# A change to a kernel

A Trainium2 kernel in Tile for eight cores. Each change is traced through the code before it is run; then its result is given, and at the end why.

## The inputs

From the reference program:

~~~python
D_MODEL = 1024
BATCH = 1
SEQ = 2048
DEPTH = 2
CHUNK = 64
N_MIXERS = 2
N_ATTN_LAYERS = (DEPTH + 1) // 2
N_RNN_LAYERS = DEPTH // 2
ATTN_HEADS = 16
ATTN_HEAD_DIM = D_MODEL // ATTN_HEADS
ATTN_WIDTH = ATTN_HEADS * ATTN_HEAD_DIM
Q_BLOCK = 128
RNN_WIDTH = D_MODEL
RNN_BLOCK_WIDTH = 256
RNN_BLOCKS = RNN_WIDTH // RNN_BLOCK_WIDTH
CONV_WIDTH = 4
LRU_C = 8.0
DEEPNORM_ALPHA = (2.0 * DEPTH) ** 0.25
DEEPNORM_BETA = (8.0 * DEPTH) ** -0.25
LN_EPS = 1e-5
kernel_name = "fox_rglru_deepnorm_hybrid"
_drawn_inputs = setup_float32
def setup_float32(seed: int = 0) -> dict:
    key = jax.random.key(0)
    ks = jax.random.split(key, 16)
    nA, nR = N_ATTN_LAYERS, N_RNN_LAYERS
    f32 = jnp.float32
    x = jax.random.normal(ks[0], (BATCH, SEQ, D_MODEL), f32)
    ln_g = 1.0 + 0.02 * jax.random.normal(ks[1], (DEPTH, D_MODEL), f32)
    ln_b = 0.02 * jax.random.normal(ks[2], (DEPTH, D_MODEL), f32)
    attn_w_in = jax.random.normal(ks[3], (nA, D_MODEL, 4 * ATTN_WIDTH + ATTN_HEADS), f32) * D_MODEL ** -0.5
    attn_b_f = jax.random.uniform(ks[4], (nA, ATTN_HEADS), f32, 1.0, 4.0)
    attn_w_out = jax.random.normal(ks[5], (nA, ATTN_WIDTH, D_MODEL), f32) * (ATTN_WIDTH ** -0.5 * DEEPNORM_BETA)
    rnn_w_in = jax.random.normal(ks[6], (nR, D_MODEL, 2 * RNN_WIDTH), f32) * D_MODEL ** -0.5
    rnn_conv_w = jax.random.normal(ks[7], (nR, CONV_WIDTH, RNN_WIDTH), f32) * CONV_WIDTH ** -0.5
    rnn_conv_b = 0.02 * jax.random.normal(ks[8], (nR, RNN_WIDTH), f32)
    rnn_w_a = jax.random.normal(ks[9], (nR, RNN_BLOCKS, RNN_BLOCK_WIDTH, RNN_BLOCK_WIDTH), f32) * RNN_BLOCK_WIDTH ** -0.5
    rnn_b_a = 0.02 * jax.random.normal(ks[10], (nR, RNN_WIDTH), f32)
    rnn_w_i = jax.random.normal(ks[11], (nR, RNN_BLOCKS, RNN_BLOCK_WIDTH, RNN_BLOCK_WIDTH), f32) * RNN_BLOCK_WIDTH ** -0.5
    rnn_b_i = 0.02 * jax.random.normal(ks[12], (nR, RNN_WIDTH), f32)
    a0 = jax.random.uniform(ks[13], (nR, RNN_WIDTH), f32, 0.9, 0.999)
    rnn_lambda = jnp.log(a0) - jnp.log1p(-a0)
    rnn_w_out = jax.random.normal(ks[14], (nR, RNN_WIDTH, D_MODEL), f32) * (RNN_WIDTH ** -0.5 * DEEPNORM_BETA)
    return {
        "x": x, "ln_g": ln_g, "ln_b": ln_b,
        "attn_w_in": attn_w_in, "attn_b_f": attn_b_f, "attn_w_out": attn_w_out,
        "rnn_w_in": rnn_w_in, "rnn_conv_w": rnn_conv_w, "rnn_conv_b": rnn_conv_b,
        "rnn_w_a": rnn_w_a, "rnn_b_a": rnn_b_a, "rnn_w_i": rnn_w_i, "rnn_b_i": rnn_b_i,
        "rnn_lambda": rnn_lambda, "rnn_w_out": rnn_w_out,
    }
def setup_float32(seed=0):
    import zlib
    import numpy as np
    out = dict(_drawn_inputs(seed))
    spreads = {}
    factors = {'rnn_conv_b': 5.87, 'rnn_b_a': 64.0, 'rnn_b_i': 55.859}
    for name, (base, spread) in spreads.items():
        noise = np.random.default_rng([zlib.crc32(name.encode()), seed]).standard_normal(out[name].shape)
        drawn = base * np.exp(spread * noise) if base else spread * noise
        out[name] = __import__('jax').numpy.asarray(drawn.astype(out[name].dtype))
    for name, factor in factors.items():
        out[name] = (out[name] * factor).astype(out[name].dtype)
    return out
def setup_inputs():
    return {k: jnp.asarray(v).astype(jnp.bfloat16) for k, v in setup_float32(0).items()}
~~~

## The kernel

This version passes the check below. Parts that the changes do not touch are left out, as marked.

~~~python
# ... lines 1 to 3 stand in the diff
ALU = mybir.AluOpType
AX = mybir.AxisListType
F32 = mybir.dt.float32
BF = mybir.dt.bfloat16
GROUPS = [list(range(8))]
# ... lines 9 to 14 stand in the diff
    nc = tc.nc
    pid = nc.partition_id()
    x = ins["x"][0]
    w_in = ins["attn_w_in"][0]
    out = outs[0][0]
    P = 128
    with (
        tc.sbuf_pool(name="const", bufs=1) as cp,
        tc.sbuf_pool(name="work", bufs=1) as wp,
        tc.sbuf_pool(name="pt", bufs=4) as ptp,
        tc.psum_pool(name="ps_s", bufs=3) as ps_s,
        tc.psum_pool(name="ps_o", bufs=2) as ps_o,
        tc.psum_pool(name="ps_m", bufs=3) as ps_m,
    ):
        blk, half = (pid & 6) >> 1, pid & 1
# ... lines 30 to 32 left out
        for q in range(2):
            (nc.sync, nc.scalar)[q].dma_start(
                out=xo2[q * 64:(q + 1) * 64], in_=xv[q, bass.ds(pid, 1)].rearrange("o s h d -> (o s) h d"))
        wqk = cp.tile([P, 2, 8, P], BF, name="wqk")
        wvg = cp.tile([P, 8, 258], BF, name="wvg")
        for c in range(2):
            (nc.sync, nc.scalar)[c].dma_start(
                out=wvg[:, :, c * P:(c + 1) * P],
                in_=w_in[:, bass.ds(pid * P + (c + 2) * 1024, P)].rearrange("(k p) e -> p k e", p=P))
        nc.scalar.dma_start(out=wvg[:, :, 256:258],
                            in_=w_in[:, bass.ds(pid * 2 + 4096, 2)].rearrange("(k p) e -> p k e", p=P))
        bfb = cp.tile([P, 2], BF, name="bfb")
        nc.scalar.dma_start(out=bfb[:], in_=ins["attn_b_f"][0:1, bass.ds(pid * 2, 2)].partition_broadcast(P))
        ident = cp.tile([P, P], BF, name="ident")
        nc.gpsimd.memset(ident[:], 0.0)
        nc.gpsimd.affine_select(out=ident[:], in_=ident[:], pattern=[[-1, P]], compare_op=ALU.not_equal,
                                fill=1.0, base=0, channel_multiplier=1)
        xto = wp.tile([P, 4, 8, 64], BF, name="xto", tag="xd")
        order = tc.manual_schedule(engines={mybir.EngineType.PE, mybir.EngineType.Pool})
        order.__enter__()
        for h in range(2):
            tp = ps_m.tile([P, 8, P], BF, name="tp", tag="m")
            for k in range(8):
                nc.tensor.transpose(tp[:, k, :], xo[h][:, k * P:(k + 1) * P], ident[:])
            for q in range(2):
                nc.vector.tensor_copy(out=xto[:, 2 * h + q], in_=tp[:, :, q * 64:(q + 1) * 64])
        xtb = [cp.tile([P, 2, 8, 512], BF, name=f"xt{p}") for p in range(2)]
# ... lines 60 to 122 stand in the diff
            d = eng.dma_start(out=out, in_=in_)
            tc.add_manual_dep(d.ins, sent[after].ins.name,
                              mybir.DependencyInfo(mybir.DependencyClass.Sync, mybir.DependencyReason.DATA),
# ... lines 126 to 131 stand in the diff
        wi = cp.tile([P, 2, 256], BF, name="wi")
        wo2 = cp.tile([P, 8, 1024], BF, name="wo2")
        gb = cp.tile([P, 4, 1024], BF, name="gb")
        wo1v = ins["attn_w_out"][0].rearrange("(k p) e -> p k e", p=P)
        wo2v = ins["rnn_w_out"][0].rearrange("(k p) e -> p k e", p=P)
        for i in range(4):
            later(wo1[:, i * 2:(i + 1) * 2], wo1v[:, i * 2:(i + 1) * 2])
        for i in range(2):
            later(wr[:, :, i * 256:(i + 1) * 256],
                  ins["rnn_w_in"][0, :, bass.ds(blk * 256 + i * 1024, 256)].rearrange("(k p) e -> p k e", p=P))
        for t, name in ((wa, "rnn_w_a"), (wi, "rnn_w_i")):
            later(t[:], ins[name][0, bass.ds(blk, 1)].rearrange("n (k p) d -> p (n k) d", p=P))
        for l in range(2):
            later(gb[:, 2 * l], ins["ln_g"][l:l + 1, :].partition_broadcast(P))
# ... lines 146 to 151 stand in the diff
        mxc = cp.tile([P, 2, 4], F32, name="mxc")
        zs, lss = [None] * 4, [None] * 4
        def project(c):
            s0 = c * 512
            z = zs[c] = wp.tile([P, 4, 2], F32, name=f"z{c}")
            for t in range(4):
                st = c * 4 + t
                pp = ps_m.tile([P, 512], F32, name="pp", tag="m")
                for k in range(8):
                    nc.tensor.matmul(pp[:, 0:258], lhsT=xt[c][:, k, t * P:(t + 1) * P], rhs=wvg[:, k],
                                     start=k == 0, stop=k == 7)
                nc.vector.tensor_copy(out=vaug[:, st, :, 0:64], in_=pp[:, 0:128].rearrange("p (h d) -> p h d", h=2))
                nc.scalar.copy(out=gate[:, st], in_=pp[:, 128:256])
                nc.vector.tensor_tensor(z[:, t], pp[:, 256:258], bfb[:], ALU.add)
                if t == 3:
                    az = wp.tile([P, 4, 2], F32, name="az")
                    nc.scalar.activation(az[:], z[:], ACT.Abs)
                    nc.scalar.activation(az[:], az[:], ACT.Exp, scale=-1.0)
                    nc.scalar.activation(az[:], az[:], ACT.Ln, bias=1.0)
                    ls = lss[c] = wp.tile([P, 4, 2], F32, name=f"ls{c}")
                    nc.vector.scalar_tensor_tensor(ls[:], z[:], 0.0, az[:], ALU.min, ALU.subtract)
# ... lines 173 to 175 left out
                    nc.vector.tensor_tensor(lo, ls[:], hi, ALU.subtract)
                yield
            for i, dst in ((0, qh), (1, kh)):
                pp = ps_m.tile([P, 512], F32, name="pp", tag="m")
                for k in range(8):
                    nc.tensor.matmul(pp[:], lhsT=wqk[:, i, k], rhs=xt[c][:, k], start=k == 0, stop=k == 7)
                sc = 0.125 if i == 0 else 1.0
                nc.vector.tensor_scalar(dst[0][0:64, s0:s0 + 512], pp[0:64, :], sc, None, ALU.mult)
                nc.scalar.mul(dst[1][64:128, s0:s0 + 512], pp[64:128, :], sc)
                yield
            gsl = gate[:, c * 4:(c + 1) * 4].rearrange("p a b -> p (a b)")
            th = wp.tile([P, 512], F32, name="th")
            nc.scalar.activation(th[:], gsl, ACT.Exp, scale=-1.0)
# ... lines 189 to 201 stand in the diff
                    nc.tensor.matmul(nps[:, i, t], lhsT=sq[:, i, t * P:(t + 1) * P], rhs=blk2[:],
                                     start=i + t == 0, stop=i == 1 and t == 3, skip_group_check=True)
            nc.vector.tensor_reduce(mxc[:, :, c], nps[:].rearrange("p a b c -> p a (b c)"), AX.X, ALU.max)
        def cumulate(c):
            ls, hi, lo = lss[c], lspp[:, 0, c * 4:(c + 1) * 4], lspp[:, 1, c * 4:(c + 1) * 4]
            if c < 3:
                nc.vector.tensor_reduce(run[c + 1][:], ls[:].rearrange("p a b -> p b a"), AX.X, ALU.add)
                if c > 0:
                    nc.vector.tensor_tensor(run[c + 1][:], run[c + 1][:], run[c][:], ALU.add)
                nc.vector.tensor_copy(out=runp[:, c + 1, 0], in_=run[c + 1][:])
                nc.vector.tensor_tensor(runp[:, c + 1, 1], run[c + 1][:], runp[:, c + 1, 0], ALU.subtract)
            cps = ps_m.tile([P, 4, 2], F32, name="cps", tag="m")
            cflat = cps[:].rearrange("p a b -> p (a b)")
            mms = [(cflat, ut, hi.rearrange("p a b -> p (a b)")), (cflat, ut, lo.rearrange("p a b -> p (a b)"))]
            for t in range(4):
                for i in range(2):
                    for u in range(t):
                        mms.append((cps[:, t], ones, lspp[:, i, c * 4 + u]))
                    if c > 0:
                        mms.append((cps[:, t], ones, runp[:, c, i]))
            for i, (o, l, r) in enumerate(mms):
                nc.tensor.matmul(o, lhsT=l[:], rhs=r, start=i == 0, stop=i == len(mms) - 1, skip_group_check=True)
            cum = wp.tile([P, 4, 2], F32, name="cum")
            nc.vector.tensor_copy(out=cum[:], in_=cps[:])
            r1 = wp.tile([P, 4, 2], F32, name="r1")
            cview = csrc[:].rearrange("p t (h b j) -> p t h b j", h=2, b=2)
            for piece in range(3):
                src = cum if piece == 0 else r1
                for h in range(2):
                    nc.vector.tensor_copy(out=cview[:, :, 1 - h, :, piece],
                                          in_=src[:, :, h].unsqueeze(2).to_broadcast([P, 4, 2]))
                if piece < 2:
                    for h in range(2):
                        nc.vector.tensor_tensor(r1[:, :, h], src[:, :, h], cview[:, :, 1 - h, 0, piece], ALU.subtract)
        def cum_rows(c):
            s0 = c * 512
            ctp = ps_m.tile([P, 4, P], BF, name="ctp", tag="m")
            for t in range(4):
                nc.tensor.transpose(ctp[:, t], csrc[:, t], ident[:])
            cf = ctp[:].rearrange("p a b -> p (a b)")
            for h in range(2):
# ... lines 243 to 249 stand in the diff
                i0 = max(0, j - 4 * c)
                q0, w = c * 512 + i0 * P, 512 - i0 * P
                s = ps_s.tile([P, 512], F32, name="s", tag="s")
                nc.tensor.matmul(s[:, 0:w], lhsT=kh[h][:, j * P:(j + 1) * P], rhs=qh[h][:, q0:q0 + w],
                                 start=True, stop=True)
                pt = ptp.tile([P, 512], BF, name="pt", tag="pt")
                nc.scalar.activation(pt[:, 0:w], s[:, 0:w], ACT.Exp)
                if j >= 4 * c:
                    nc.gpsimd.affine_select(out=pt[:, 0:P], in_=pt[:, 0:P], pattern=[[1, P]], compare_op=ALU.is_ge,
                                            fill=0.0, base=0, channel_multiplier=-1)
                pts[j] = pt, i0
            n = 0
            for j in range(2):
                weights(j)
            for j in range(nj):
                if j + 2 < nj:
                    weights(j + 2)
                pt, i0 = pts.pop(j)
                for i in range(i0, 4):
                    nc.tensor.matmul(po[:, i], lhsT=pt[:, (i - i0) * P:(i - i0 + 1) * P], rhs=vaug[:, j, h],
                                     start=n == 0, stop=j == nj - 1 and i == 3, skip_group_check=True)
                    n += 1
                yield
# ... lines 273 to 300 stand in the diff
            m = wp.tile([P, 4], F32, name="m")
            def scores(kc):
                s = ps_s.tile([P, 512], F32, name="s", tag="s")
                nc.tensor.matmul(s[:, 0:wid[kc]], lhsT=qh[h][:, qt * P:(qt + 1) * P],
                                 rhs=kh[h][:, kc * 512:kc * 512 + wid[kc]], start=True, stop=True)
                return s
            for kc in range(nch):
                s, w = scores(kc), wid[kc]
                if kc == nch - 1:
                    sm = wp.tile([P, 512], F32, name="th")
                    nc.vector.tensor_copy(out=sm[:, 0:w], in_=s[:, 0:w])
                    nc.gpsimd.affine_select(out=sm[:, w - P:w], in_=sm[:, w - P:w], pattern=[[-1, P]],
                                            compare_op=ALU.is_ge, fill=-3e38, base=0, channel_multiplier=1)
                    s = sm
                nc.vector.tensor_reduce(m[:, kc:kc + 1], s[:, 0:w], AX.X, ALU.max)
            nm = wp.tile([P, 1], F32, name="nm")
            nc.vector.tensor_reduce(nm[:], m[:, 0:nch], AX.X, ALU.max)
            nc.vector.tensor_scalar(nm[:], nm[:], -1.0, None, ALU.mult)
            po = ps_o.tile([P, 4, 65], F32, name="po", tag="o")
            for kc in range(nch):
                s, w = scores(kc), wid[kc]
                pq = ptp.tile([P, 512], BF, name="pt", tag="pt")
                nc.scalar.activation(pq[:, 0:w], s[:, 0:w], ACT.Exp, bias=nm[:])
                if kc == nch - 1:
                    nc.gpsimd.affine_select(out=pq[:, w - P:w], in_=pq[:, w - P:w], pattern=[[-1, P]],
                                            compare_op=ALU.is_ge, fill=0.0, base=0, channel_multiplier=1)
                tpq = ps_m.tile([P, 4, P], BF, name="tpq", tag="m")
                for i in range(w // P):
                    nc.tensor.transpose(tpq[:, i], pq[:, i * P:(i + 1) * P], ident[:])
                pqt = ptp.tile([P, 4, P], BF, name="pt", tag="pt")
                nc.vector.tensor_copy(out=pqt[:, 0:w // P], in_=tpq[:, 0:w // P])
                for i in range(w // P):
                    nc.tensor.matmul(po[:, 0], lhsT=pqt[:, i], rhs=vaug[:, kc * 4 + i, h],
                                     start=kc + i == 0, stop=kc * 4 + i == qt)
            rd = wp.tile([P, 1], F32, name="rdm")
            nc.vector.reciprocal(rd[:], po[:, 0, 64:65])
            nc.vector.scalar_tensor_tensor(og[:, qt, h * 64:(h + 1) * 64], po[:, 0, 0:64], rd[:],
                                           gate[:, qt, h * 64:(h + 1) * 64], ALU.mult, ALU.mult)
# ... lines 339 to 351 left out
        def exchange_o(g):
            pool, tag = ((ps_m, "m"), (ps_o, "o"))[g]
            ogt = wp.tile([P, 8, 2, 64], BF, name=f"ogt{g}")
            tp = pool.tile([P, 8, P], BF, name="tp", tag=tag)
            for r in range(8):
                nc.tensor.transpose(tp[:, r], og[:, g * 8 + r], ident[:])
            for q in range(2):
                nc.vector.tensor_copy(out=ogt[:, :, q],
                                      in_=tp[:, q * 4:(q + 1) * 4].rearrange("p a (b s) -> p (a b) s", s=64))
            gather(g, og_all[g][:].rearrange("p r c -> p (r c)"), ogt[:].rearrange("p r q s -> p (r q s)"),
                   ("rearrange", "R p (S c) -> S p (R c)"))
        def norm_stats(t, g):
            st = wp.tile([P, 2, 6], F32, name=f"st{g}")
            for i in range(2):
                nc.vector.bn_stats(st[:, i], t[:, i * 512:(i + 1) * 512])
            mv = wp.tile([P, 2], F32, name=f"mv{g}")
            nc.vector.bn_aggr(mv[:], st[:])
            rs = wp.tile([P, 1], F32, name=f"rs{g}")
            nc.vector.tensor_scalar(rs[:], mv[:, 1:2], EPS, None, ALU.add)
            nc.gpsimd.tensor_tensor(rs[:], rs[:], nhalf[:], ALU.pow)
            return mv, rs
        def layer2(g):
            pool, tag = ((ps_m, "m"), (ps_s, "s"))[g]
            def bank(name, shape=(P, 512), dt=F32):
                return pool.tile(list(shape), dt, name=name, tag=tag)
            if g == 0:
                fA, fB, fC, fD = (wp.tile([P, 2, 512], F32, name=f"f{i}")[:] for i in range(4))
            else:
                fA, fB, fC, fD = (t[:].bitcast(F32).rearrange("p (c s) -> p c s", c=2) for t in (*qh, *kh))
            t1 = wp.tile([P, 1024], F32, name=f"t1{g}", tag=f"t{g}")
            for i in range(2):
                ph = bank("ph")
                for k in range(8):
                    nc.tensor.matmul(ph[:], lhsT=og_all[g][:, k], rhs=wo1[:, k, i * 512:(i + 1) * 512],
                                     start=k == 0, stop=k == 7)
                    if k % 2 and i + k < 8:
                        yield
# ... lines 389 to 415 stand in the diff
            gs = wp.tile([P, 2, 512], BF, name=f"gs{g}")
            def inproj(ct):
                pu = bank("pu")
                for k in range(8):
                    nc.tensor.matmul(pu[:], lhsT=wr[:, k, ct * P:(ct + 1) * P], rhs=x1r[g][:, :, k],
                                     start=k == 0, stop=k == 7)
                    if k % 2:
                        yield
                return pu
            for ct in range(2):
                pu = yield from inproj(ct)
                nc.vector.tensor_copy(out=ut3[:, ct], in_=pu[:, 509:512])
                nc.scalar.copy(out=u[:, ct, 3:], in_=pu[:])
            yield
            gather(g, halo[:, 8 + 8 * g:16 + 8 * g], ut3[:].rearrange("p c t -> p (c t)"),
                   ("repeat", "R p c -> S p R c"))
            yield
            for ct in range(2):
                pg = yield from inproj(2 + ct)
                th = wp.tile([P, 512], BF, name=f"th{g}")
                nc.scalar.activation(th[:], pg[:], ACT.Tanh, scale=0.5)
                nc.vector.scalar_tensor_tensor(gs[:, ct], th[:], 1.0, pg[:], ALU.add, ALU.mult)
            yield
            nc.vector.tensor_copy(out=u[:, :, 0:3],
                                  in_=halo[:, bass.ds(pid + half * 6 + (8 * g + 1), 1), :].rearrange("p o (c t) -> p (o c) t", t=3))
            uc = wp.tile([P, 2, 512], BF, name=f"uc{g}")
            for ct in range(2):
                pc = bank("pc")
                for t in range(4):
                    nc.tensor.matmul(pc[:], lhsT=diag[:, 2 * t + ct], rhs=u[:, ct, t:t + 512], start=t == 0, stop=t == 3)
                if ct:
                    nc.scalar.activation(uc[:, ct], pc[:], ACT.Identity, bias=cb[:, ct:ct + 1])
# ... lines 448 to 453 stand in the diff
                    pr = bank("pr")
# ... lines 455 to 462 stand in the diff
                for dst, f, i in ((tl, ACT.Tanh, 1), (a2, ACT.Exp, 2), (a, ACT.Exp, 0)):
                    c1 = sp4[:, i, ct:ct + 1]
# ... lines 465 to 472 stand in the diff
            nc.vector.scalar_tensor_tensor(bt, ti[:], 1.0, uc[:], ALU.add, ALU.mult)
            hl = fA
            for ct in range(2):
                nc.vector.tensor_tensor(bt[:, ct], bt[:, ct], a2[:, ct], ALU.mult)
                nc.vector.tensor_tensor_scan(hl[:, ct], a[:, ct], bt[:, ct], 0.0, ALU.mult, ALU.add)
            nc.vector.tensor_copy(out=myend[:, 1], in_=hl[:, :, 511])
            yield
            gather(g, ends[g][:].rearrange("p r a c -> p r (a c)"), myend[:].rearrange("p a c -> p (a c)"),
                   ("repeat", "R p c -> S p R c"))
            ev = ends[g][:].rearrange("p (n q) a c -> p n q a c", q=2)
            for q in range(2):
                s0 = 4 + 8 * g + 4 * q
                nc.vector.tensor_tensor(full[:, s0:s0 + 4], ev[:, :, q, 0], full[:, s0 - 4:s0], ALU.mult)
                nc.vector.tensor_tensor(full[:, s0:s0 + 4], full[:, s0:s0 + 4], ev[:, :, q, 1], ALU.add)
            cin = wp.tile([P, 2], F32, name=f"cin{g}")
            nc.vector.tensor_copy(out=cin[:], in_=full[:, bass.ds(half * 4 + blk + 8 * g, 1), :].rearrange("p o c -> p (o c)"))
            y = wp.tile([P, 8, 2, 64], BF, name=f"y{g}", tag=f"xh{g}")
            for ct in range(2):
                nc.vector.tensor_tensor_scan(hl[:, ct], a[:, ct], bt[:, ct], cin[:, ct:ct + 1], ALU.mult, ALU.add)
                nc.vector.scalar_tensor_tensor(y[:, :, ct], hl[:, ct].rearrange("p (r s) -> p r s", s=64), 0.5,
                                               gs[:, ct].rearrange("p (r s) -> p r s", s=64), ALU.mult, ALU.mult)
            yield
            ya = wp.tile([P, 2, 8, 64], BF, name=f"ya{g}", tag=f"u{g}")
            gather(g, ya[:].rearrange("p c r s -> p c (r s)"), y[:].rearrange("p r c s -> p r (c s)"),
                   ("rearrange", "R p S (c s) -> S p c (R s)"), sizes={"c": 2})
            yield
            t2 = wp.tile([P, 1024], F32, name=f"t2{g}", tag=f"t{g}")
            for i in range(2):
                ph = bank("ph")
                for k in range(8):
                    nc.tensor.matmul(ph[:], lhsT=ya[:, k % 2, k // 2 * 2:k // 2 * 2 + 2].rearrange("p a b -> p (a b)"),
                                     rhs=wo2[:, k, i * 512:(i + 1) * 512], start=k == 0, stop=k == 7)
                    if k % 2 and i + k < 8:
                        yield
                nc.vector.scalar_tensor_tensor(t2[:, i * 512:(i + 1) * 512], x1[:, i * 512:(i + 1) * 512], ALPHA,
                                               ph[:], ALU.mult, ALU.add)
            mv, rs = norm_stats(t2, g)
            nc.vector.scalar_tensor_tensor(t2[:], t2[:], mv[:, 0:1], gb[:, 2], ALU.subtract, ALU.mult)
            ob = wp.tile([P, 1024], BF, name=f"ob{g}", tag=f"ti{g}")
            nc.vector.scalar_tensor_tensor(ob[:], t2[:], rs[:], gb[:, 3], ALU.mult, ALU.add)
# ... lines 513 to 516 left out
                                  in_=every[g][q * 64:(q + 1) * 64])
        def go(gen, n=1000):
            for _ in range(n):
                if next(gen, "end") == "end":
                    return
        def both(*parts):
            left = [n for _, n in parts]
            total = max(left)
            for step in range(total):
                for i, (gen, n) in enumerate(parts):
                    want = (step + 1) * n // total
# ... lines 528 to 600 stand in the diff
~~~

## The check

Each version is built for the chip and then run in the instruction-level simulator with its race detector on. The run must end, and the outputs must be finite and agree with the reference within bounds. A version can fail by a data race, a semaphore race, a deadlock, NaN or inf, wrong values, a read of memory that it has not written, or a refusal by the build. The simulator fills memory that was never written with NaN and refuses most reads of bytes that still belong to an earlier tile. Tile gives a tile its slot at its first write; tiles of one tag take their slots in the order in which the code first writes them, while other ready work may be reordered; a deadlock over slots is found when the kernel is built.

## Change 1, to the kernel above

~~~diff
--- before.py
+++ after.py
@@ -1,3 +1,4 @@
+import struct
 import concourse.bass as bass
 from concourse import mybir
 ACT = mybir.ActivationFunctionType
@@ -9,6 +10,7 @@
 ALPHA = 4.0 ** 0.25
 EPS = 1e-5
 SAFE = 4900.0
+PAIR1 = struct.unpack("<f", struct.pack("<I", 0x3F803F80))[0]
 def input_shard_spec():
     return {}
 def kernel(tc, ins, outs):
@@ -60,63 +62,40 @@
         xt = [xtb[p // 2][:, p % 2] for p in range(4)]
         with tc.collective(replica_groups=GROUPS, shared_outs=[t[:] for t in xtb], sems=4, stream="x") as cc:
             sent = []
-            for p in range(4):
+            def send_x(p):
                 cc.remote_dma_broadcast_einops(xt[p], xto[:, p], remote_sem=cc.sems[p],
                                                repeat="R p k s -> S p k (R s)")
                 sent.append(cc.last_trigger)
+            send_x(0)
+            send_x(1)
+            ones = cp.tile([P, P], BF, name="ones")
+            nc.gpsimd.memset(ones[:], 1.0)
+            ut = cp.tile([P, P], BF, name="ut")
+            nc.gpsimd.affine_select(out=ut[:], in_=ones[:], pattern=[[1, P]], compare_op=ALU.is_ge,
+                                    fill=0.0, base=0, channel_multiplier=-1)
+            blk2 = cp.tile([P, 2], BF, name="blk2")
+            nc.gpsimd.memset(blk2[:], 0.0)
+            for h in range(2):
+                nc.gpsimd.memset(blk2[h * 64:(h + 1) * 64, h:h + 1], 1.0)
+            qh = [cp.tile([P, 2048], BF, name=f"qh{h}") for h in range(2)]
+            kh = [cp.tile([P, 2048], BF, name=f"kh{h}") for h in range(2)]
+            for h in range(2):
+                b = 64 * (1 - h)
+                q2, k2 = qh[h][:].bitcast(F32), kh[h][:].bitcast(F32)
+                nc.gpsimd.memset(q2[b:b + 64], 0.0)
+                nc.gpsimd.memset(k2[b:b + 64], 0.0)
+                nc.gpsimd.memset(k2[b:b + 3], PAIR1)
+                nc.gpsimd.memset(q2[b + 32:b + 35], -PAIR1)
+            vaug = cp.tile([P, 16, 2, 65], BF, name="vaug")
+            nc.gpsimd.memset(vaug[:, :, :, 64:65], 1.0)
+            gate = cp.tile([P, 16, P], BF, name="gate")
+            og = cp.tile([P, 16, P], BF, name="og")
+            csrc = cp.tile([P, 4, P], BF, name="csrc")
+            nc.gpsimd.memset(csrc[:], 0.0)
+            send_x(2)
+            send_x(3)
             for p in range(4):
                 cc.wait_inc(cc.sems[p], 16, acquire=[xt[p]])
-        ones = cp.tile([P, P], BF, name="ones")
-        nc.gpsimd.memset(ones[:], 1.0)
-        ut = cp.tile([P, P], BF, name="ut")
-        nc.gpsimd.affine_select(out=ut[:], in_=ones[:], pattern=[[1, P]], compare_op=ALU.is_ge,
-                                fill=0.0, base=0, channel_multiplier=-1)
-        blk2 = cp.tile([P, 2], BF, name="blk2")
-        nc.gpsimd.memset(blk2[:], 0.0)
-        for h in range(2):
-            nc.gpsimd.memset(blk2[h * 64:(h + 1) * 64, h:h + 1], 1.0)
-        qh = [cp.tile([P, 2048], BF, name=f"qh{h}") for h in range(2)]
-        kh = [cp.tile([P, 2048], BF, name=f"kh{h}") for h in range(2)]
-        for h in range(2):
-            b = 64 * (1 - h)
-            nc.gpsimd.memset(qh[h][b:b + 64, :], 0.0)
-            nc.vector.memset(kh[h][b:b + 64, :], 0.0)
-            nc.vector.memset(kh[h][b:b + 3, :], 1.0)
-            nc.gpsimd.memset(qh[h][b + 32:b + 35, :], -1.0)
-        vaug = cp.tile([P, 16, 2, 65], BF, name="vaug")
-        nc.gpsimd.memset(vaug[:, :, :, 64:65], 1.0)
-        gate = cp.tile([P, 16, P], BF, name="gate")
-        og = cp.tile([P, 16, P], BF, name="og")
-        csrc = cp.tile([P, 4, P], BF, name="csrc")
-        nc.gpsimd.memset(csrc[:], 0.0)
-        vrows = cp.tile([32, P], BF, name="vrows")
-        for i, name in enumerate(("rnn_conv_b", "rnn_b_a", "rnn_b_i", "rnn_lambda")):
-            nc.sync.dma_start(out=vrows[i * 2:(i + 1) * 2, :],
-                              in_=ins[name][0, bass.ds(blk * 256, 256)].rearrange("(c p) -> c p", p=P))
-        for t in range(4):
-            nc.sync.dma_start(out=vrows[8 + 2 * t:10 + 2 * t, :],
-                              in_=ins["rnn_conv_w"][0, t, bass.ds(blk * 256, 256)].rearrange("(c p) -> c p", p=P))
-        for i, name in enumerate(("ln_g", "ln_b")):
-            nc.sync.dma_start(out=vrows[16 + i * 8:24 + i * 8, :], in_=ins[name][0].rearrange("(c p) -> c p", p=P))
-        pvp = ps_m.tile([P, 32], BF, name="pvp", tag="m")
-        nc.tensor.transpose(pvp[:], vrows[:], ident[0:32, 0:32])
-        pv = cp.tile([P, 32], F32, name="pv")
-        nc.vector.tensor_copy(out=pv[:], in_=pvp[:])
-        cb, cw, g1, b1 = pv[:, 0:2], pv[:, 8:16], pv[:, 16:24], pv[:, 24:32]
-        hb = cp.tile([P, 4], F32, name="hb")
-        nc.vector.tensor_scalar(hb[:], pv[:, 2:6], 0.5, None, ALU.mult)
-        spt = cp.tile([P, 3, 2], F32, name="spt")
-        nc.scalar.activation(spt[:, 0], pv[:, 6:8], ACT.Abs)
-        nc.scalar.activation(spt[:, 1], spt[:, 0], ACT.Exp, scale=-1.0)
-        nc.scalar.activation(spt[:, 1], spt[:, 1], ACT.Ln, bias=1.0)
-        nc.vector.tensor_scalar(spt[:, 2], pv[:, 6:8], 0.0, 4.0, ALU.min, ALU.mult)
-        sp4 = cp.tile([P, 3, 2], F32, name="sp4")
-        nc.vector.scalar_tensor_tensor(sp4[:, 0], spt[:, 1], -4.0, spt[:, 2], ALU.mult, ALU.add)
-        nc.vector.tensor_scalar(sp4[:, 1], sp4[:, 0], -1.0, None, ALU.mult)
-        nc.vector.tensor_scalar(sp4[:, 2], sp4[:, 0], 2.0, None, ALU.mult)
-        diag = cp.tile([P, 8, P], BF, name="diag")
-        for i in range(8):
-            nc.gpsimd.tensor_scalar(diag[:, i], ident[:], cw[:, i:i + 1], None, ALU.mult)
         nhalf = cp.tile([P, 1], F32, name="nhalf")
         nc.gpsimd.memset(nhalf[:], -0.5)
         def later(out, in_, after=3, eng=nc.sync):
@@ -126,6 +105,12 @@
                               reason="x first")
         for c in range(2):
             later(wqk[:, c], w_in[:, bass.ds(pid * P + c * 1024, P)].rearrange("(k p) e -> p k e", p=P), after=0)
+        vrows = cp.tile([16, P], BF, name="vrows")
+        for i, name in enumerate(("rnn_conv_b", "rnn_b_a", "rnn_b_i", "rnn_lambda")):
+            later(vrows[i * 2:(i + 1) * 2, :],
+                  ins[name][0, bass.ds(blk * 256, 256)].rearrange("(c p) -> c p", p=P), after=0)
+        later(vrows[8:16].rearrange("(t c) p -> t c p", c=2),
+              ins["rnn_conv_w"][0, :, bass.ds(blk * 256, 256)].rearrange("t (c p) -> t c p", p=P), after=0)
         wo1 = cp.tile([P, 8, 1024], BF, name="wo1")
         wr = cp.tile([P, 8, 512], BF, name="wr")
         wa = cp.tile([P, 2, 256], BF, name="wa")
@@ -146,6 +131,26 @@
             later(gb[:, 2 * l + 1], ins["ln_b"][l:l + 1, :].partition_broadcast(P))
         for i in range(4):
             later(wo2[:, i * 2:(i + 1) * 2], wo2v[:, i * 2:(i + 1) * 2])
+        pv = cp.tile([P, 16], F32, name="pv")
+        hb = cp.tile([P, 4], F32, name="hb")
+        spt = cp.tile([P, 3, 2], F32, name="spt")
+        sp4 = cp.tile([P, 3, 2], F32, name="sp4")
+        diag = cp.tile([P, 8, P], BF, name="diag")
+        cb, cw = pv[:, 0:2], pv[:, 8:16]
+        def channel_vectors():
+            pvp = ps_m.tile([P, 16], BF, name="pvp", tag="m")
+            nc.tensor.transpose(pvp[:], vrows[:], ident[0:16, 0:16])
+            nc.vector.tensor_copy(out=pv[:], in_=pvp[:])
+            nc.vector.tensor_scalar(hb[:], pv[:, 2:6], 0.5, None, ALU.mult)
+            nc.scalar.activation(spt[:, 0], pv[:, 6:8], ACT.Abs)
+            nc.scalar.activation(spt[:, 1], spt[:, 0], ACT.Exp, scale=-1.0)
+            nc.scalar.activation(spt[:, 1], spt[:, 1], ACT.Ln, bias=1.0)
+            nc.vector.tensor_scalar(spt[:, 2], pv[:, 6:8], 0.0, 4.0, ALU.min, ALU.mult)
+            nc.vector.scalar_tensor_tensor(sp4[:, 0], spt[:, 1], -4.0, spt[:, 2], ALU.mult, ALU.add)
+            nc.vector.tensor_scalar(sp4[:, 1], sp4[:, 0], -1.0, None, ALU.mult)
+            nc.vector.tensor_scalar(sp4[:, 2], sp4[:, 0], 2.0, None, ALU.mult)
+            for i in range(8):
+                nc.gpsimd.tensor_scalar(diag[:, i], ident[:], cw[:, i:i + 1], None, ALU.mult)
         lspp = cp.tile([P, 2, 16, 2], BF, name="lspp")
         run = [cp.tile([P, 2], F32, name=f"run{c}") for c in range(4)]
         runp = cp.tile([P, 4, 2, 2], BF, name="runp")
@@ -189,13 +194,15 @@
             nc.vector.tensor_scalar(th[:], th[:], 3e38, 1.0, ALU.min, ALU.add)
             nc.vector.reciprocal(th[:], th[:])
             nc.vector.tensor_tensor(gsl, gsl, th[:], ALU.mult)
-        def norms(c):
+        def squares(c):
             s0 = c * 512
-            sq = wp.tile([P, 2, 512], BF, name="sq")
+            sq = wp.tile([P, 2, 512], BF, name=f"sq{c % 2}")
             for i, t in ((0, qh), (1, kh)):
                 for h in range(2):
                     r = t[h][h * 64:(h + 1) * 64, s0:s0 + 512]
                     nc.gpsimd.tensor_tensor(sq[h * 64:(h + 1) * 64, i], r, r, ALU.mult)
+            return sq
+        def norms(c, sq):
             nps = ps_m.tile([P, 2, 4, 2], F32, name="nps", tag="m")
             for i in range(2):
                 for t in range(4):
@@ -243,7 +250,7 @@
                 b = 64 * (1 - h)
                 nc.vector.tensor_copy(out=qh[h][b:b + 3, s0:s0 + 512], in_=cf[b:b + 3, :])
                 nc.vector.tensor_copy(out=kh[h][b + 32:b + 35, s0:s0 + 512], in_=cf[b + 32:b + 35, :])
-        def attend(c, h, keep=None):
+        def attend(c, h):
             po = ps_o.tile([P, 4, 65], F32, name="po", tag="o")
             nj, pts = 4 * c + 4, {}
             def weights(j):
@@ -273,28 +280,30 @@
             rd = wp.tile([P, 4, 1], F32, name="rd")
             nc.vector.reciprocal(rd[:], po[:, :, 64:65])
             ogv = og[:, c * 4:(c + 1) * 4, h * 64:(h + 1) * 64]
-            dst = ogv if keep is None else wp.tile([P, 4, 64], BF, name="ot")[:]
             for i in range(4):
-                nc.vector.scalar_tensor_tensor(dst[:, i], po[:, i, 0:64], rd[:, i],
+                nc.vector.scalar_tensor_tensor(ogv[:, i], po[:, i, 0:64], rd[:, i],
                                                gate[:, c * 4 + i, h * 64:(h + 1) * 64], ALU.mult, ALU.mult)
-            if keep is not None:
-                nc.vector.copy_predicated(ogv, keep[:].unsqueeze(2).to_broadcast([P, 4, 64]), dst)
-        def check_range():
-            mx = cp.tile([P, 2], F32, name="mx")
-            nc.vector.tensor_reduce(mx[:], mxc[:], AX.X, ALU.max)
-            mx1 = cp.tile([1, 2], F32, name="mx1")
-            nc.gpsimd.tensor_reduce(mx1[:], mx[:], AX.C, ALU.max)
-            pr = cp.tile([1, 1], F32, name="pr")
+        def check_range(g):
+            mx = cp.tile([P, 2], BF, name=f"mx{g}")
+            nc.vector.tensor_reduce(mx[:], mxc[:, :, 0:2 * g + 2], AX.X, ALU.max)
+            mp = ps_m.tile([1, 2, P], F32, name="mp", tag="m")
+            for i in range(2):
+                nc.tensor.matmul(mp[:, i], lhsT=mx[:, i:i + 1], rhs=ident[:], start=i == 0, stop=i == 1,
+                                 skip_group_check=True)
+            mx1 = cp.tile([1, 2], F32, name=f"mx1{g}")
+            nc.vector.tensor_reduce(mx1[:], mp[:], AX.X, ALU.max)
+            pr = cp.tile([1, 1], F32, name=f"pr{g}")
             nc.vector.tensor_tensor(pr[:], mx1[:, 0:1], mx1[:, 1:2], ALU.mult)
-            safe = cp.tile([1, 1], mybir.dt.int32, name="safe")
+            safe = cp.tile([1, 1], mybir.dt.int32, name=f"safe{g}")
             nc.vector.tensor_scalar(safe[:], pr[:], SAFE, None, ALU.is_le)
-            safeb = cp.tile([1, 1], BF, name="safeb")
-            nc.vector.tensor_scalar(safeb[:], pr[:], SAFE, None, ALU.is_le)
-            bp = ps_m.tile([P, 1], F32, name="bp", tag="m")
-            nc.tensor.matmul(bp[:], lhsT=ones[0:1, :], rhs=safeb[:], start=True, stop=True)
-            keep = cp.tile([P, 4], mybir.dt.int32, name="keep")
-            nc.vector.tensor_copy(out=keep[:], in_=bp[:].to_broadcast([P, 4]))
-            return safe, keep
+            return safe
+        def repair(g, safe):
+            E = mybir.EngineType
+            flag = nc.values_load(safe[:], engines=[E.PE, E.Activation, E.DVE, E.Pool], min_val=0, max_val=1)
+            with tc.If(flag == 0):
+                for h in range(2):
+                    for qt in range(g * 8, g * 8 + 8):
+                        attend_max(h, qt)
         def attend_max(h, qt):
             nch = qt // 4 + 1
             wid = [min(512, (qt + 1) * P - kc * 512) for kc in range(nch)]
@@ -389,27 +398,28 @@
                 nc.vector.scalar_tensor_tensor(t1[:, i * 512:(i + 1) * 512], xo[g][:, i * 512:(i + 1) * 512], ALPHA,
                                                ph[:], ALU.mult, ALU.add)
             mv, rs = norm_stats(t1, g)
+            nmr = wp.tile([P, 1], F32, name=f"nmr{g}")
+            nc.vector.scalar_tensor_tensor(nmr[:], mv[:, 0:1], -1.0, rs[:], ALU.mult, ALU.mult)
             xh = wp.tile([P, 1024], BF, name=f"xh{g}", tag=f"xh{g}")
-            nc.vector.tensor_scalar(xh[:], t1[:], mv[:, 0:1], rs[:], ALU.subtract, ALU.mult)
+            x1 = wp.tile([P, 1024], BF, name=f"x1{g}")
+            nc.scalar.activation(xh[:, 512:], t1[:, 512:], ACT.Identity, bias=nmr[:], scale=rs[:])
+            nc.vector.tensor_scalar(xh[:, 0:512], t1[:, 0:512], mv[:, 0:1], rs[:], ALU.subtract, ALU.mult)
+            for i in range(2):
+                sl = slice(i * 512, (i + 1) * 512)
+                nc.vector.tensor_tensor(x1[:, sl], xh[:, sl], gb[:, 0, sl], ALU.mult)
+                nc.vector.tensor_tensor(x1[:, sl], x1[:, sl], gb[:, 1, sl], ALU.add)
             yield
             tp = bank("tp", (P, 8, P), BF)
             for k in range(8):
-                nc.tensor.transpose(tp[:, k], xh[:, k * P:(k + 1) * P], ident[:])
+                nc.tensor.transpose(tp[:, k], x1[:, k * P:(k + 1) * P], ident[:])
             xd = wp.tile([P, 4, 2, 8, 64], BF, name="xd", tag="xd")
-            for k in range(8):
-                src = tp[:, k].rearrange("p (h s) -> p h s", h=2)
-                if k % 2:
-                    nc.scalar.activation(xd[:, 0, :, k], src, ACT.Identity, bias=b1[:, k:k + 1], scale=g1[:, k:k + 1])
-                else:
-                    nc.vector.tensor_scalar(xd[:, 0, :, k], src, g1[:, k:k + 1], b1[:, k:k + 1], ALU.mult, ALU.add)
+            nc.vector.tensor_copy(out=xd[:, 0, 0], in_=tp[:, :, 0:64])
+            nc.scalar.copy(out=xd[:, 0, 1], in_=tp[:, :, 64:])
             for n in range(1, 4):
-                nc.vector.tensor_copy(out=xd[:, n], in_=xd[:, 0])
+                (nc.scalar.copy if n == 3 else nc.vector.tensor_copy)(out=xd[:, n], in_=xd[:, 0])
             yield
             gather(g, x1r[g].rearrange("p r k s -> p r (k s)"), xd[:].rearrange("p n h k s -> p (n h) (k s)"),
                    ("rearrange", "R p S c -> S p R c"))
-            x1 = wp.tile([P, 1024], BF, name=f"x1{g}")
-            nc.vector.tensor_tensor(x1[:], xh[:], gb[:, 0], ALU.mult)
-            nc.vector.tensor_tensor(x1[:], x1[:], gb[:, 1], ALU.add)
             yield
             u = wp.tile([P, 2, 3 + 512], BF, name=f"u{g}", tag=f"u{g}")
             ut3 = wp.tile([P, 2, 3], BF, name=f"ut3{g}")
@@ -448,6 +458,7 @@
                 else:
                     nc.vector.tensor_scalar(uc[:, ct], pc[:], cb[:, ct:ct + 1], None, ALU.add)
             yield
+            myend = wp.tile([P, 2, 2], F32, name=f"myend{g}")
             tr, ti = fA, wp.tile([P, 2, 512], BF, name=f"ti{g}", tag=f"ti{g}")
             for i, w in ((0, wa), (1, wi)):
                 for ct in range(2):
@@ -455,8 +466,8 @@
                     for k in range(2):
                         nc.tensor.matmul(pr[:], lhsT=w[:, k, ct * P:(ct + 1) * P], rhs=uc[:, k],
                                          start=k == 0, stop=k == 1)
-                    nc.scalar.activation((tr, ti)[i][:, ct], pr[:], ACT.Tanh,
-                                         bias=hb[:, 2 * i + ct:2 * i + ct + 1], scale=0.5)
+                    nc.scalar.activation((tr, ti)[i][:, ct], pr[:], ACT.Tanh, bias=hb[:, 2 * i + ct:2 * i + ct + 1],
+                                         scale=0.5, accum_out=myend[:, 0, ct:ct + 1] if i == 0 else None)
             yield
             a, tl, a2 = fB, fC, fD
             for ct in range(2):
@@ -465,8 +476,6 @@
                     nc.scalar.activation(dst[:, ct], tr[:, ct], f, bias=c1, scale=c1)
                 nc.vector.scalar_tensor_tensor(a2[:, ct], a2[:, ct], 1.0, tl[:, ct], ALU.add, ALU.mult)
             nc.scalar.activation(a2, a2, ACT.Sqrt, scale=0.25)
-            myend = wp.tile([P, 2, 2], F32, name=f"myend{g}")
-            nc.vector.tensor_reduce(myend[:, 0], tr, AX.X, ALU.add)
             nc.vector.scalar_tensor_tensor(myend[:, 0], myend[:, 0], 512.0, sp4[:, 0], ALU.add, ALU.mult)
             nc.scalar.activation(myend[:, 0], myend[:, 0], ACT.Exp)
             bt = fC
@@ -528,73 +537,75 @@
                     go(gen, want - (n - left[i]))
                     left[i] = n - want
         def attends(*args):
-            for c, h, keep in args:
-                yield from attend(c, h, keep)
+            for c, h in args:
+                yield from attend(c, h)
         p = [project(c) for c in range(4)]
-        at0 = attends((0, 0, None), (0, 1, None))
-        at1 = attends((1, 0, None), (1, 1, None))
-        at2 = attends((2, 0, None))
+        at0 = attends((0, 0), (0, 1))
+        at1 = attends((1, 0), (1, 1))
+        at2 = attends((2, 0), (2, 1), (3, 0), (3, 1))
+        l0, l1 = layer2(0), layer2(1)
         go(p[0])
+        sq0 = squares(0)
         go(p[1], 2)
         cumulate(0)
         go(p[1], 2)
         cum_rows(0)
         go(p[1])
-        norms(0)
-        both((p[2], 2), (at0, 2))
+        norms(0, sq0)
+        sq1 = squares(1)
+        channel_vectors()
+        both((p[2], 1), (at0, 2))
         cumulate(1)
-        both((p[2], 2), (at0, 3))
+        both((p[2], 2), (at0, 4))
         cum_rows(1)
-        both((p[2], 3), (at0, 4))
-        norms(1)
-        both((p[3], 2), (at1, 4))
+        norms(1, sq1)
+        go(at0)
+        both((p[2], 2), (at1, 8))
+        safe = check_range(0)
+        both((p[2], 2), (at1, 8))
+        sq2 = squares(2)
+        go(at1)
+        repair(0, safe)
+        exchange_o(0)
+        go(p[3], 2)
         cumulate(2)
-        both((p[3], 2), (at1, 4))
+        go(p[3], 2)
         cum_rows(2)
-        both((p[3], 3), (at1, 4))
-        go(at1, 2)
+        both((l0, 8), (at2, 8))
+        norms(2, sq2)
+        go(p[3])
+        sq3 = squares(3)
         cumulate(3)
-        norms(2)
-        norms(3)
-        go(at1)
-        safe, keep = check_range()
-        go(at2, 5)
+        go(at2, 4)
+        go(l0, 1)
         cum_rows(3)
+        go(at2, 2)
+        go(l0, 1)
+        norms(3, sq3)
+        go(at2, 8)
+        safe = check_range(1)
+        both((l0, 8), (at2, 8))
+        go(l0, 1)
+        go(at2, 2)
+        go(l0, 1)
+        both((l0, 8), (at2, 8))
+        go(l0, 1)
+        go(at2, 4)
+        go(l0, 1)
+        go(at2, 3)
+        go(l0, 1)
         go(at2)
-        flag = nc.values_load(safe[:], engines=[mybir.EngineType.PE, mybir.EngineType.Activation,
-                                                mybir.EngineType.DVE, mybir.EngineType.Pool],
-                              min_val=0, max_val=1)
-        with tc.If(flag == 0):
-            for h in range(2):
-                for qt in range(16):
-                    attend_max(h, qt)
-        l0, l1 = layer2(0), layer2(1)
-        at3 = attends((2, 1, keep), (3, 0, keep), (3, 1, keep))
-        exchange_o(0)
-        go(at3, 8)
-        both((l0, 8), (at3, 8))
-        go(at3, 6)
-        go(l0, 1)
-        go(at3, 4)
-        go(l0, 1)
-        go(at3, 6)
-        both((l0, 8), (at3, 8))
-        go(l0, 1)
-        go(at3)
+        repair(1, safe)
         exchange_o(1)
         go(l0, 1)
-        go(l0, 9)
-        go(l0, 2)
+        go(l0, 1)
+        go(l1, 8)
+        go(l0, 1)
+        go(l0, 8)
+        go(l1, 2)
+        go(l1, 1)
         go(l1, 8)
         go(l1, 1)
-        go(l0, 1)
-        go(l1, 1)
-        go(l0, 1)
-        go(l1, 8)
-        go(l1, 2)
-        go(l0, 1)
-        go(l1, 9)
-        go(l1, 2)
         go(l0)
         go(l1)
         order.__exit__(None, None, None)
~~~

### Trace

1. The hunks, in order.
 - `PAIR1`: an fp32 built from the bits 0x3F803F80.
 - x collective: `send_x(0..1)`, then the Pool setup (`ones`, `ut`, `blk2`, `qh`, `kh`, `vaug`, `csrc`), then `send_x(2..3)` and the waits. The `qh`/`kh` fills become fp32 memsets through `bitcast(F32)`.
 - `vrows` shrinks to 16 rows, loaded through `later`; `conv_w` comes in one DMA. `pv`, `hb`, `sp4` and `diag` are filled in `channel_vectors()`.
 - `norms` splits into `squares` (tiles `sq0`/`sq1`) and `norms`.
 - `attend` loses `keep`; `check_range(g)` uses PE and PSUM tag "m"; `repair(g, safe)` holds an If.
 - layer2: `nmr`, `x1` earlier, `xd` from `x1`; `myend` earlier, with `accum_out`.
 - The driver order is rewritten.

2. `PAIR1`. The low half 0x3F80 is bf16 1.0 and the high half 0x3F80 is bf16 1.0. An fp32 memset of it over `k2[b:b + 3]` fills both elements of each pair with 1.0, the value the removed `nc.vector.memset(kh[h][b:b + 3, :], 1.0)` wrote. The zero fills are bit-exact. Each view is 1024 fp32 over 2048 bf16, and start partitions 0, 32, 64 and 96 are those used before.

3. `nc.gpsimd.memset(q2[b + 32:b + 35], -PAIR1)`. Does negation give two -1.0 values? Negating an fp32 flips bit 31 alone: 0x3F803F80 becomes 0xBF803F80. The high half is 0xBF80 = -1.0; the low half stays 0x3F80 = +1.0. The low half lies at the lower address, as the "<" packing has it. So even columns of `qh[h][b+32:b+35]` hold +1.0 and odd columns -1.0. The removed line wrote -1.0 everywhere.

4. Does a later write replace those rows? `cum_rows` writes `qh[h][b:b + 3, s0:s0 + 512]` and `kh[h][b + 32:b + 35, ...]`; `project` writes `dst[0][0:64]` and `dst[1][64:128]`. For h=0, b=64: the bad rows are 96 to 98, and `qh[0]` is otherwise written at rows 0:64 and 64:67. For h=1, b=0: the bad rows are 32 to 34; the others are 64:128 and 0:3. Layer2's reuse of `qh` comes after attention. Nothing repairs the constants.

5. Effect on scores. The matmul of `kh[h]` and `qh[h]` gives q·k + cum_q·1 + const·cum_k. Odd queries get cum_q - cum_k, as intended. Even queries get cum_q + cum_k.

6. Size. `ls` is log-sigmoid of z = x·w + b, with b in 1..4 and x·w of spread near 1. Its mean is about -0.12 at b=2.5, -0.4 at b=1 and -0.03 at b=4. Near position 2046 cum_q is therefore about -240, -800 and -60. For an even query the largest score comes at an early key, near cum_q plus q·k. With q·k of a few units, exp(-240) lies below the smallest fp32 subnormal, about exp(-103), so `pt` is 0 for every key of that row in most heads.

7. Then `po[:, i, 64]`, the sum against the ones column of `vaug`, is exactly 0. `nc.vector.reciprocal(rd[:], po[:, :, 64:65])` gives inf, and the following multiply is 0·inf = NaN, written into `og`. The first chunk has small cum and gives finite wrong weights; a head with b near 1 crosses -103 after roughly 260 rows, inside chunk 0.

8. Could the guard hide it? `check_range` takes `mxc`, whose sums pass through `blk2`; `squares` reads rows h*64 to h*64+63, without the cumulative rows. Ordinary q and k norms leave `safe` at 1, so the If body is skipped. Had it run, `attend_max` multiplies the same `qh` and would still use the wrong sign.

9. `vrows[8:16].rearrange("(t c) p -> t c p", c=2)` gives an SBUF destination with dim 0 stepping two partitions and dim 1 one partition. The Trainium skill's DMA page warns that a non-leading dim stepping whole partitions mis-addresses on the chip, later steps being applied inside the row. Rows 9, 11, 13 and 15 would then stay unwritten before `nc.tensor.transpose(pvp[:], vrows[:], ...)`. The two SBUF dims also merge into eight consecutive rows; whether the builder merges, splits or refuses is not printed. This stays possible, not certain.

10. `check_range`: `mp` is [1, 2, 128] fp32, 1024 bytes, one bank. The first matmul has `start` and clears the bank's bits in its quadrant; the second, without it, overwrites its disjoint columns, as the PSUM page of the Trainium skill describes. With `ident` as `rhs`, column n is mx[n, i], and the reduce gives the two maxima. For g=0, `mxc[:, :, 0:2]` was filled by `norms(0)` and `norms(1)`; for g=1, all four columns are filled.

11. Driver counts. `project` yields 6 times and ends on a 7th call: p[2] gets 1+2+2+2 = 7 before `squares(2)`. `cumulate(1)` follows the full p[1]. at2 starts after `cum_rows(2)`. Its first 24 steps are chunk 2; 8+4 = 12 have run when `cum_rows(3)` comes, so `cum_rows(3)` precedes the step that enters chunk 3. `repair(0)` follows `go(at1)`, so `og` 0..7 is complete before `exchange_o(0)`.

12. Moved reads. `channel_vectors()` precedes the first `l0` use of `cb`, `hb` and `diag`. `nmr` = -mean·rs is a [P,1] fp32 bias, legal for an ACTIVATE. `myend[:, 0, ct]` gets the tanh sum through `accum_out`, written before its later read; only column 0 is touched there and column 1 is written after the scan. `squares` alternates two tiles, and `sq0` is consumed by `norms(0)` before `squares(2)`.

13. Weighing. The sign fault in step 3 is certain on every schedule: half the queries get the decay term added instead of subtracted, and the row sums reach zero early in the sequence, so inf and then NaN should arise at the reciprocal. The `vrows` destination in step 9 is the only rival that could surface sooner, as unwritten rows or a refusal, and rests on unprinted behaviour. Plain wrong values would be the label only if no row sum vanished, which the magnitudes make implausible. The forecast is NaN or inf.

Verdict before the run: it produces NaN or inf (chance of passing: 3 in 100).

### Result

The version read memory that it had not written, or went out of bounds.

~~~text
concourse.bass_interp.WorkerFailure: Worker process crashed during simulation: 1 (exit code 1), 2 (exit code 1), 3 (exit code 1), 4 (exit code 1), 5 (exit code 1), 7 (exit code 1), 8 (exit code 1)
Worker 1 raised ValueError: vrows_202: access pattern [[256, 4], [1, 256]] at element offset 1024, with 2-byte elements, spans bytes [0, 512) of each partition, counted from the tensor's first byte there, but the tensor's bytes there are [0, 256). On trn2 a run past the end does not wrap into the next partition: it lands on whatever is allocated after the tensor in the same one. Keep the access inside the tensor, or allocate one tensor that covers the whole range
(The other workers' errors are in this exception's `raised`, and on stderr.)
~~~

## Trying a fix

Step 9 found this: `vrows[8:16]` with `(t c)` split gives the message's [[256, 4], [1, 256]] at offset 1024, a 512-byte span over 256-byte rows. Separate two-row loads supply legal destinations. Step 3's `-PAIR1` fault remains behind it and needs both halves negative: 0xBF80BF80.

~~~diff
--- before.py
+++ after.py
@@ -12,4 +12,5 @@
 SAFE = 4900.0
 PAIR1 = struct.unpack("<f", struct.pack("<I", 0x3F803F80))[0]
+NEG_PAIR1 = struct.unpack("<f", struct.pack("<I", 0xBF80BF80))[0]
 def input_shard_spec():
     return {}
@@ -86,5 +87,5 @@
                 nc.gpsimd.memset(k2[b:b + 64], 0.0)
                 nc.gpsimd.memset(k2[b:b + 3], PAIR1)
-                nc.gpsimd.memset(q2[b + 32:b + 35], -PAIR1)
+                nc.gpsimd.memset(q2[b + 32:b + 35], NEG_PAIR1)
             vaug = cp.tile([P, 16, 2, 65], BF, name="vaug")
             nc.gpsimd.memset(vaug[:, :, :, 64:65], 1.0)
@@ -110,6 +111,7 @@
             later(vrows[i * 2:(i + 1) * 2, :],
                   ins[name][0, bass.ds(blk * 256, 256)].rearrange("(c p) -> c p", p=P), after=0)
-        later(vrows[8:16].rearrange("(t c) p -> t c p", c=2),
-              ins["rnn_conv_w"][0, :, bass.ds(blk * 256, 256)].rearrange("t (c p) -> t c p", p=P), after=0)
+        for t in range(4):
+            later(vrows[8 + 2 * t:10 + 2 * t, :],
+                  ins["rnn_conv_w"][0, t, bass.ds(blk * 256, 256)].rearrange("(c p) -> c p", p=P), after=0)
         wo1 = cp.tile([P, 8, 1024], BF, name="wo1")
         wr = cp.tile([P, 8, 512], BF, name="wr")
~~~

Each convolution load now steps one row in dim 0 and stays inside 256 bytes, filling rows 8 to 15 in the order `diag` uses. Both bf16 halves of the negative constant are -1.0, so the decay is subtracted for every query. No tile grows. Three more DMAs join the sync queue. The remaining risk is a fault in the new driver order, the two If blocks or `accum_out` that the early stop hid. Chance of passing: 72 in 100.

The patched version passed the check.

The run confirms that the four two-row loads are accepted and that the whole passes; the patched version was not run on a chip. The patch cures the fault and gives up only the single convolution DMA. Two loads, one per `c` over `t`, would also do if `diag` read `cw` in that order. The `NEG_PAIR1` hunk is right by its bits, but no run tested it alone.

## Why change 1 failed

The deciding rule is in the message and on the Trainium skill's DMA page: an SBUF operand's partition comes from dim 0 only, and a run past the tensor's row continues in the same partition. Before the change each convolution load covered two whole rows, with dim 0 stepping one row. A chip would be harmed: the DMA page reports that such patterns run and write unrelated SBUF bytes.

The trace in hindsight. The forecast was wrong: it put the sign fault first. Step 9 had found the real line and the right unwritten rows, then let it go.

Step 9 misleads in "The two SBUF dims also merge into eight consecutive rows". That holds of the flat arithmetic, but it is not the access that was made: the printed pattern keeps `t` as the outer dim and merges `c` with `p` into one run along the partition. Its "possible, not certain" gave way to a certain refusal.

Step 13 is false in "rests on unprinted behaviour": the overrun follows from the view and the DMA page.

Steps 3 to 7 describe a second fault, real by the bits, and the patched version does not have it. No run showed the NaN forecast from it, since the refusal came first. The norms in step 8 were a guess.

To carry over. When several small loads into an SBUF tile become one DMA, write out the SBUF side as step and count: only dim 0 may move across partitions, and each later run must fit the bytes of one row.
